# A change to a kernel

A Trainium2 kernel in raw Bass. Each change is traced through the code before it is run; then its result is given, and at the end why.

## The inputs

From the reference program:

~~~python
D_MODEL = 1024
BATCH = 1
SEQ = 1024
DEPTH = 1
N_MIXERS = 2
N_META = 16
CHUNK = 64
FRONT_PAD = CHUNK - N_META
MLSTM_HEADS = 4
MLSTM_DQK = 128
MLSTM_DV = 256
GLA_HEADS = 4
GLA_DK = 128
GLA_DV = 256
GLA_GATE_RANK = 16
GLA_TAU = 16.0
N_GROUPS = 4
EXPERTS_PER_GROUP = 8
N_EXPERTS = N_GROUPS * EXPERTS_PER_GROUP
TOP_K = 2
D_EXPERT = 512
MOE_BLOCK = 128
DEEPNORM_ALPHA = (2.0 * DEPTH) ** 0.25
DEEPNORM_BETA = (8.0 * DEPTH) ** -0.25
LN_EPS = 1e-5
NEG = -1e30
kernel_name = "hybrid_mlstm_gla_hier_moe_deepnorm"
~~~

The reference program's inputs, by name, type and shape:

~~~text
x: float32 [1, 1024, 1024]
meta_tokens: float32 [16, 1024]
l0_w_in: float32 [1024, 3080]
l0_b_gates: float32 [8]
l0_head_norm_w: float32 [1024]
l0_w_out: float32 [1024, 1024]
l0_ln1_g: float32 [1024]
l0_ln1_b: float32 [1024]
l0_w_group: float32 [1024, 4]
l0_b_group: float32 [4]
l0_w_router: float32 [1024, 32]
l0_b_router: float32 [32]
l0_w_gate: float32 [32, 1024, 512]
l0_w_up: float32 [32, 1024, 512]
l0_w_down: float32 [32, 512, 1024]
l0_ln2_g: float32 [1024]
l0_ln2_b: float32 [1024]
l1_w_in: float32 [1024, 3088]
l1_w_gate_up: float32 [16, 512]
l1_b_gate: float32 [512]
l1_head_norm_w: float32 [1024]
l1_w_out: float32 [1024, 1024]
l1_ln1_g: float32 [1024]
l1_ln1_b: float32 [1024]
l1_w_group: float32 [1024, 4]
l1_b_group: float32 [4]
l1_w_router: float32 [1024, 32]
l1_b_router: float32 [32]
l1_w_gate: float32 [32, 1024, 512]
l1_w_up: float32 [32, 1024, 512]
l1_w_down: float32 [32, 512, 1024]
l1_ln2_g: float32 [1024]
l1_ln2_b: float32 [1024]
~~~

## The kernel

This version passes the check below. Parts that the changes do not touch are left out, as marked.

~~~python
import concourse.bass as bass
from concourse import mybir
F32 = mybir.dt.float32
F32R = mybir.dt.float32r
BF16 = mybir.dt.bfloat16
I32 = mybir.dt.int32
U32 = mybir.dt.uint32
ALU = mybir.AluOpType
ACT = mybir.ActivationFunctionType
AX = mybir.AxisListType.X
P = 128
D = 1024
KC = D // P
NMETA = 16
T = 1040
L = 116
NT = 9
TP = L * NT
H = 4
DQ = 128
DV = 256
QSCALE = DQ ** -0.5
ALPHA = 2.0 ** 0.25
EPS = 1e-5
NEG = -1e30
GROUPS = 4
PER_GROUP = 8
NE = 32
FE = 512
FC = FE // P
PIECE = 4096
# ... lines 32 to 35 left out
def wait(eng, sem, value):
    if isinstance(value, int) and value <= 0:
        return
    eng.wait_ge(sem, value)
# ... lines 40 to 43 left out
def build(nc, hcat, w_in, b_gates, head_norm_w, w_out, ln1_g, ln1_b, w_group, b_group, w_router,
# ... lines 45 to 47 left out
    proj = nc.dram_tensor("proj", (TP, 3072), F32).ap()
# ... lines 49 to 62 left out
    raw = [at(f"raw{s}", [P, PIECE]) for s in range(3)]
    whi = [at(f"whi{s}", [P, PIECE], F32R) for s in range(2)]
    wlo = [at(f"wlo{s}", [P, PIECE], F32R) for s in range(2)]
    stream_end = cursor[0]
    ident = at("ident", [P, P])
    identb = at("identb", [P, L], BF16)
    maskb = at("maskb", [P, L], BF16)
    upto = at("upto", [P, L])
    beforeb = at("beforeb", [P, L], BF16)
    onesb = at("onesb", [P, P], BF16)
    ones = at("ones", [P, 2])
    selneg = at("selneg", [H, H, P])
    selpos = at("selpos", [H, H, P])
    hnw = at("hnw", [P, KC])
    wg_raw = at("wg_raw", [P, KC, 2 * H])
    wg_hi = at("wg_hi", [P, KC, 2 * H], F32R)
    wg_lo = at("wg_lo", [P, KC, 2 * H], F32R)
    bg = at("bg", [P, 2 * H])
    gts = at("gts", [P, NT, 2 * H])
    ga = at("ga", [P, NT, H])
    gb = at("gb", [P, NT, H])
    glf = at("glf", [P, NT, H])
# ... lines 85 to 90 left out
    wprev = at("wprev", [P, NT, H])
    bl = at("bl", [H, NT])
    mcar = at("mcar", [H, NT + 1])
    mcl = at("mcl", [H, 2 * NT])
    cm = at("cm", [H, NT, L])
    lg = at("lg", [P, NT, GROUPS + NE])
# ... lines 97 to 103 left out
    xhi = at("xhi", [P, KC, TP], F32R)
    xlo = at("xlo", [P, KC, TP], F32R)
    xt_at = cursor[0]
    xt = [at(f"xt{i}", [P, D]) for i in range(2)]
    stage = [at(f"stage{i}", [P, 512]) for i in range(3)]
# ... lines 109 to 111 left out
    qk = at("qk", [P, 2, H, DQ])
    vext = at("vext", [P, H, DV + 1])
    osig = at("osig", [P, H, DV])
    hres = at("hres", [P, D])
    qs = at("qs", [P, H, DQ])
    ks = at("ks", [P, H, DQ])
    qT = at("qT", [P, H * L])
    qsT = at("qsT", [P, H * L])
    kT = at("kT", [P, H * L])
    ew = at("ew", [P, H * L])
    sw = at("sw", [P, H * L])
    num = at("num", [P, H, DV + 1])
    cst = at("cst", [P, H, DV + 1])
    gt = at("gt", [P, H, DV])
    gated = at("gated", [P, H, DV])
    ohi = at("ohi", [P, KC, L], F32R)
    olo = at("olo", [P, KC, L], F32R)
    z1 = at("z1", [P, D])
    h1t = at("h1t", [P, D])
    h1T = at("h1T", [P, KC, L])
    g1 = at("g1", [P, D])
    b1 = at("b1", [P, D])
    wgr = at("wgr", [P, KC, GROUPS + NE])
    bgr = at("bgr", [P, GROUPS + NE])
# ... lines 136 to 192 left out
    ps = [nc.alloc_psum_tensor(f"bank{i}", [P, 512], F32) for i in range(8)]
    S = {}
    def sem(name):
# ... lines 196 to 201 stand in the diff
    scattered = [sem(f"scattered{s}") for s in range(2)]
    y_landed = [sem(f"y_landed{s}") for s in range(2)]
    out_stored = [sem(f"out_stored{s}") for s in range(2)]
    names = """params consts xT_mm x_hi x_lo gate_mm gate_l b_mm a_rows aT_mm m_rows mb_mm
        gate_exp hi_done lo_done blk_mm bank_free stored stage_free ones_ready sp_passed pool_passed
        qk_in v_in o_in h_in qs_done t_mm t_cp e_mm s_mm ew_done sw_done n_mm num_done u_mm
        c_done gt_done gated_done ot_mm o_hi o_lo y_mm z_done ln_done h1_done h1_stored ht_mm
        ht_cp lg_mm lg_done
        r_exp r_arg r_hot rk_mm r_rhs_done v_mm routed wts_stored wts_in
        index_ready xgT_mm xg_hi xg_lo g_mm silu_done u2_mm gu_done guT_mm g_hi g_lo y2_mm y_cp
# ... lines 212 to 221 stand in the diff
    G0 = 8
    def rows_load(eng, dst, src, s):
        eng.dma_start(dst[0:112], src[0:112]).then_inc(s, 16)
        eng.dma_start(dst[112:L], src[112:L]).then_inc(s, 16)
    block = nc.Block()
    block.__enter__()
# ... lines 228 to 238 stand in the diff
            wait(sp, N["xT_mm"], 2 * (n - 1))
            sp.dma_start(xt[n % 2][0:112, :], hcat[n * L:n * L + 112, :]).then_inc(xt_landed[n % 2], 16)
# ... lines 241 to 256 stand in the diff
        sp.wait_ge(N["stored"], 16 * 6 * NT)
        sp.wait_ge(N["gate_exp"], 1)
        sp.dma_start(g1[:], vec(ln1_g, P)).then_inc(N["params"], 16)
        sp.dma_start(b1[:], vec(ln1_b, P)).then_inc(N["params"], 16)
        sp.dma_start(wgr[:, :, 0:GROUPS], w_group.rearrange("(p k) n -> p k n", k=KC)).then_inc(N["params"], 16)
        sp.dma_start(wgr[:, :, GROUPS:], w_router.rearrange("(p k) n -> p k n", k=KC)).then_inc(N["params"], 16)
        sp.dma_start(bgr[:, 0:GROUPS], vec(b_group, P)).then_inc(N["params"], 16)
        sp.dma_start(bgr[:, GROUPS:], vec(b_router, P)).then_inc(N["params"], 16)
        def load_residual(c):
            rows = rows_of(sp, c)
            wait(sp, N["z_done"], c * 2)
            rows_load(sp, hres[0:L, :], hcat[rows, :], N["h_in"])
        def load_tile(c):
            rows = rows_of(sp, c)
            src = proj[rows, :]
            wait(sp, N["t_mm"], c * 3)
            sp.sem_inc(N["sp_passed"], 1)
            wait(sp, N["qs_done"], c * 2)
            rows_load(sp, qk[0:L].rearrange("p a h d -> p (a h d)"), src[:, 0:1024], N["qk_in"])
# ... lines 276 to 285 stand in the diff
        load_residual(NT - 1)
        sp.wait_ge(N["routed"], 1)
        pairs_m1 = sp.value_load(npm1[0:1, 0:1], min_val=NE // 2 - 1, max_val=ITEMS // 2 - 1)
        with sp.Fori(0, pairs_m1) as i:
# ... lines 290 to 310 left out
    def _(pool):
# ... lines 312 to 323 left out
        g.affine_select(out=upto[:], in_=upto[:], compare_op=ALU.is_ge, fill=0.0, base=0, pattern=[[1, L]], channel_multiplier=-1)
        g.affine_select(out=beforeb[:], in_=beforeb[:], compare_op=ALU.is_gt, fill=0.0, base=0, pattern=[[1, L]], channel_multiplier=-1)
        g.affine_select(out=maskb[:], in_=maskb[:], compare_op=ALU.is_ge, fill=NEG, base=0, pattern=[[1, L]], channel_multiplier=-1)
        g.affine_select(out=selpos[:], in_=selpos[:], compare_op=ALU.not_equal, fill=1.0, base=0, pattern=[[-1, H], [0, P]], channel_multiplier=1)
# ... lines 328 to 346 stand in the diff
            wait(pool, N["qk_in"], c * 32 + 32)
            wait(pool, N["t_mm"], c * 3)
            wait(pool, N["u_mm"], c * 4)
            cc = bass.ds(c, 1) if not isinstance(c, int) else slice(c, c + 1)
            wint = gexp[0:L, 0, cc, :].rearrange("p n h -> p (n h)").unsqueeze(2).to_broadcast([L, H, DQ])
            wsc = gexp[0:L, 2, cc, :].rearrange("p n h -> p (n h)").unsqueeze(2).to_broadcast([L, H, DQ])
            g.tensor_tensor(qs[0:L], qk[0:L, 0], wint, ALU.mult).then_inc(N["qs_done"], 1)
            g.tensor_tensor(ks[0:L], qk[0:L, 1], wsc, ALU.mult).then_inc(N["qs_done"], 1)
        def back(c):
            rows = rows_of(pool, c)
            wait(pool, N["ln_done"], c + 1)
            wait(pool, N["h1_stored"], c * 16)
            wait(pool, N["ht_mm"], c * 2)
            g.tensor_tensor(h1t[0:L, :], z1[0:L, :], g1[0:L, :], ALU.mult)
            pool.drain()
            g.tensor_tensor(h1t[0:L, :], h1t[0:L, :], b1[0:L, :], ALU.add).then_inc(N["h1_done"], 1)
            wait(pool, N["h1_done"], c + 1)
            pool.dma_start(h1_dram[rows, :], h1t[0:L, :]).then_inc(N["h1_stored"], 16)
# ... lines 365 to 374 stand in the diff
        g.iota(r_iota[:].bitcast(I32), [[1, P]], base=0, channel_multiplier=0)
# ... lines 376 to 393 left out
        def gather(j, b):
# ... lines 395 to 398 left out
            wait(pool, N["xgT_mm"], (j - 1) * 2 if not isinstance(j, int) or j > 1 else 0)
            pool.sem_inc(N["pool_passed"], 1)
            g.indirect_dma_start(xg[b][:], None, h1_dram[0:T, :], bass.IndirectOffsetOnAxis(tix[b][:].bitcast(U32), 0),
                                 bounds_check=last_token, oob_is_err=False).then_inc(gathered[b], 16)
        def scatter(j, b):
# ... lines 404 to 408 left out
            pool.sem_inc(N["pool_passed"], 1)
# ... lines 410 to 426 left out
        for n in range(NF):
# ... lines 428 to 432 left out
            g.tensor_tensor(zn[b][:], zn[b][:], b2[:], ALU.add).then_inc(N["f_out_done"], 1)
# ... lines 434 to 436 left out
            pool.wait_ge(out_stored[b], 16 * (NF // 2))
# ... lines 438 to 502 stand in the diff
                a.activation(num[0:L, h, :], ps[5 + h % 2][0:L, 0:DV + 1], ACT.Copy).then_inc(N["num_done"], 1)
        def tail(c):
# ... lines 505 to 511 stand in the diff
                wait(act, N["y_mm"], c * 2)
                a.activation(ohi[:, 4 * q:4 * q + 4, :], ps[q][:, 0:4 * L].rearrange("p (k t) -> p k t", k=4), ACT.Copy).then_inc(N["o_hi"], 1)
        def scale(c):
            wait(act, N["gt_done"], c + 1)
            wait(act, N["ot_mm"], c * 2)
            for h in range(H):
# ... lines 518 to 541 stand in the diff
                if q == 0:
                    wait(act, N["u2_mm"], j - 1)
                a.activation(xghi[b][:, 4 * q:4 * q + 4, :].rearrange("p k t -> p (k t)"), ps[q][:], ACT.Copy).then_inc(N["xg_hi"], 1)
        def mid(j):
            wait(act, N["g_mm"], j + 1)
            wait(act, N["gu_done"], j)
            a.activation(sg[:], ps[2][:], ACT.Silu).then_inc(N["silu_done"], 1)
            wait(act, N["guT_mm"], j + 1)
            wait(act, N["y2_mm"], j * 2)
            a.activation(ghi[:].rearrange("p k t -> p (k t)"), ps[4][:], ACT.Copy).then_inc(N["g_hi"], 1)
        def y_out(j, b):
            wait(act, scattered[b], (j - b) * 8)
            for q in range(2):
                wait(act, N["y2_mm"], j * 2 + (q + 1))
                a.activation(yt[b][:, q * 512:(q + 1) * 512], ps[5 + q][:], ACT.Copy).then_inc(N["y_cp"], 1)
        act.wait_ge(N["y_mm"], 2 * NT)
# ... lines 558 to 561 left out
        a.activation(r_s[0:L, 6, :], r_s[0:L, 5, :], ACT.Exp).then_inc(N["r_exp"], 1)
# ... lines 563 to 566 left out
        def item(j, b, last=False):
# ... lines 568 to 583 left out
        for n in range(NF):
# ... lines 585 to 587 left out
            a.activation(zz[b][:], hh[b][:], ACT.Copy, scale=ALPHA).then_inc(N["y0_done"], 1)
    @block.vector
    def _(dve):
        v = nc.vector
        tt, ts, stt = v.tensor_tensor, v.tensor_scalar, v.scalar_tensor_tensor
        def rsqrt(y, x, tmp):
# ... lines 594 to 599 left out
            for _ in range(3):
                tt(tmp, y, y, ALU.mult)
                dve.drain()
                stt(tmp, tmp, -0.5, x, ALU.mult, ALU.mult)
                dve.drain()
# ... lines 605 to 631 stand in the diff
        ts(gtmp[0:L], gtmp[0:L], 1.0, None, ALU.add).then_inc(N["gate_l"], 1)
        dve.wait_ge(N["gate_l"], 5)
        stt(glf[0:L], gts[0:L, :, H:2 * H], 0.0, gtmp[0:L], ALU.min, ALU.subtract).then_inc(N["a_rows"], 1)
        for g in range(2, 6):
            lo(g)
        dve.wait_ge(N["b_mm"], 1)
# ... lines 638 to 644 stand in the diff
        dve.wait_ge(N["aT_mm"], 3)
# ... lines 646 to 649 left out
        for n in range(NT):
            v.tensor_tensor_scan(cm[:, n, :], at_[:, n, :], at_[:, n, :], mcar[:, n:n + 1], ALU.max, ALU.max)
            dve.drain()
            tt(mcar[:, n + 1:n + 2], bl[:, n:n + 1], cm[:, n, L - 1:L], ALU.add)
# ... lines 654 to 660 stand in the diff
        dve.drain()
        mprev = gmc[:, :, 0:NT].rearrange("p h n -> p n h")
        mlast = gmc[:, :, NT:2 * NT].rearrange("p h n -> p n h")
        tt(garg[0:L, 0], mprev[0:L], gcm[0:L], ALU.subtract)
        stt(garg[0:L, 1], gb[0:L], -1.0, gcm[0:L], ALU.mult, ALU.subtract)
        tt(garg[0:L, 2], ga[0:L], mlast[0:L], ALU.subtract)
# ... lines 667 to 687 stand in the diff
                s = slice(4 * q, 4 * q + 4)
                tt(olo[:, s, :], ps[q][:, 0:4 * L].rearrange("p (k t) -> p k t", k=4), ohi[:, s, :].bitcast(F32), ALU.subtract).then_inc(N["o_lo"], 1)
        def head_norm(c):
            cc = slice(c, c + 1) if isinstance(c, int) else bass.ds(c, 1)
            wait(dve, N["num_done"], c * 4 + 4)
# ... lines 693 to 710 left out
            wait(dve, N["o_in"], c * 32 + 32)
# ... lines 712 to 724 stand in the diff
            dve.drain()
            v.bn_aggr(lmv[0:L, 0:2], lst[0:L, :, :].rearrange("p a b -> p (a b)"))
            dve.drain()
# ... lines 728 to 753 stand in the diff
        dve.wait_ge(N["lg_done"], NT)
        def over_last(ap, k):
            return ap.unsqueeze(2).to_broadcast([ap.shape[0], ap.shape[1], k])
# ... lines 757 to 796 left out
        tt(sc(5), sc(3), sc(2), ALU.subtract).then_inc(N["r_arg"], 1)
# ... lines 798 to 878 left out
        def xg_lo(j, b):
            for q in range(2):
# ... lines 881 to 890 stand in the diff
        xg_lo(0, 0)
        pairs_m1 = dve.value_load(npm1[0:1, 0:1], min_val=NE // 2 - 1, max_val=ITEMS // 2 - 1)
# ... lines 893 to 900 stand in the diff
        item(0, 0)
        item(1, 1)
        with dve.Fori(1, pairs_m1) as i:
# ... lines 904 to 908 left out
        for n in range(NF):
# ... lines 910 to 913 left out
            stt(zz[b][:], yy[b][:, 1, :], wts2[:, n, 1:2], zz[b][:], ALU.mult, ALU.add).then_inc(N["fsum_done"], 1)
# ... lines 915 to 921 left out
            ts(zz[b][:], zz[b][:], fmv[:, 0:1], fmv[:, 2:3], ALU.subtract, ALU.mult).then_inc(N["fnorm_done"], 1)
    @block.tensor
    def _(pe):
        t = nc.tensor
        def mm3(out, lh, ll, rh, rl, first, last):
            t.matmul(out, lh, rh, start=first, stop=False)
# ... lines 928 to 1062 stand in the diff
        t.matmul(ps[2][0:L, 0:NT * NE], onesb[0:L, 0:L], r_acum[0:L, 0:NT, :].rearrange("p n e -> p (n e)"), start=False, stop=True)
        t.matmul(ps[3][:, 0:NE], onesb[0:L, :], r_acum[0:L, NT, :], start=True, stop=True).then_inc(N["rk_mm"], 1)
# ... lines 1065 to 1068 left out
        def rows_T(j, b):
            wait(pe, gathered[b], (j - b) * 8 + 16)
            wait(pe, N["xg_lo"], j * 2)
            xv = xg[b][:].rearrange("p (m k) -> p k m", k=KC)
            for q in range(2):
                for k in range(4):
                    last = t.transpose(ps[q][:, k * P:(k + 1) * P], xv[:, 4 * q + k, :], ident[:])
# ... lines 1076 to 1082 stand in the diff
                    last = mm3(ps[bank][:], xghi[b][:, kk, :], xglo[b][:, kk, :], wh[:, kk, :], wl[:, kk, :], kk == 0, kk == KC - 1)
                return last
# ... lines 1085 to 1092 left out
            wait(pe, N["g_lo"], j)
            gv = gu[:].rearrange("p (m k) -> p k m", k=FC)
# ... lines 1095 to 1101 stand in the diff
            wl = wlo[2][:].rearrange("p (k n) -> p k n", k=FC)
            for q in range(2):
                c = slice(q * 512, (q + 1) * 512)
# ... lines 1105 to 1137 left out
~~~

## The check

Each version is built for the chip and then run in the instruction-level simulator with its race detector on. The run must end, and the outputs must be finite and agree with the reference within bounds. A version can fail by a data race, a semaphore race, a deadlock, NaN or inf, wrong values, a read of memory that it has not written, or a refusal by the build. The simulator fills memory that was never written with NaN and refuses most reads of bytes that still belong to an earlier tile.

## Change 1, to the kernel above

~~~diff
--- before.py
+++ after.py
@@ -196,6 +196,7 @@
         if name not in S:
             S[name] = nc.alloc_semaphore(name)
         return S[name]
+    first_landed = [sem(f"first_landed{s}") for s in range(2)]
     raw_landed = [sem(f"raw_landed{s}") for s in range(3)]
     xt_landed = [sem(f"xt_landed{s}") for s in range(2)]
     gathered = [sem(f"gathered{s}") for s in range(2)]
@@ -212,10 +213,10 @@
         ln2_in y0_done fsum_done fnorm_done f_out_done""".split()
     N = {n: sem(n) for n in names}
     def piece_src(g):
-        w, c = (w_in, g) if g < 6 else (w_out, g - 6)
+        w, c = (w_in, (4, 0, 1, 2, 3, 5)[g]) if g < 6 else (w_out, g - 6)
         return w[:, c * 512:(c + 1) * 512].rearrange("(p k) n -> p k n", k=KC)
     def landed_count(g):
-        return 16 * (g // 3 + 1)
+        return 16 * (g // 3 + (g % 3 > 0))
     gate_w = w_gate.rearrange("e (p k) n -> e p (k n)", k=KC)
     up_w = w_up.rearrange("e (p k) n -> e p (k n)", k=KC)
     down_w = w_down.rearrange("e (p k) n -> e p (k n)", k=FC)
@@ -228,11 +229,11 @@
     @block.sync
     def _(sp):
         def load_piece(g):
-            wait(sp, N["lo_done"], g - 2)
+            wait(sp, N["lo_done"], 2 * (g - 2))
             sp.dma_start(raw[g % 3][:].rearrange("p (k n) -> p k n", k=KC), piece_src(g)).then_inc(raw_landed[g % 3], 16)
         def load_expert(j, e, k):
             g_slot = (G0 + k) % 3
-            wait(sp, N["lo_done"], j * 3 + (G0 + k - 2))
+            wait(sp, N["lo_done"], j * 6 + 2 * (G0 + k - 2))
             src = (gate_w, up_w, down_w)[k]
             sp.dma_start(raw[g_slot][:], src[e, :, :] if isinstance(e, int) else src[bass.ds(e, 1), :, :].rearrange("e p n -> p (e n)")).then_inc(raw_landed[g_slot], 16)
         def load_x(n):
@@ -241,16 +242,18 @@
             sp.dma_start(xt[n % 2][112:L, :], hcat[n * L + 112:(n + 1) * L, :]).then_inc(xt_landed[n % 2], 16)
         load_x(0)
         load_x(1)
-        load_piece(0)
+        for part in range(2):
+            c = slice(part * 2048, (part + 1) * 2048)
+            sp.dma_start(raw[0][:, c].rearrange("p (k n) -> p k n", k=4), piece_src(0)[:, 4 * part:4 * part + 4, :]).then_inc(first_landed[part], 16)
         vec = lambda v, n: v.rearrange("(a n) -> a n", a=1).to_broadcast([n, v.shape[0]])
         sp.dma_start(wg_raw[:], w_in[:, 3072:3072 + 2 * H].rearrange("(p k) n -> p k n", k=KC)).then_inc(N["params"], 16)
         sp.dma_start(bg[:], vec(b_gates, P)).then_inc(N["params"], 16)
         sp.dma_start(hnw[:], head_norm_w.rearrange("(p k) -> p k", k=KC)).then_inc(N["params"], 16)
         for n in range(2, NT):
             load_x(n)
-            if n < 4:
-                load_piece(n - 1)
-        for g in range(3, 8):
+            if n == 4:
+                load_piece(1)
+        for g in range(2, 8):
             load_piece(g)
         for k in range(3):
             load_expert(0, 0, k)
@@ -276,10 +279,10 @@
             wait(sp, N["u_mm"], c * 4)
             for r0, r1 in ((0, 112), (112, L)):
                 sp.dma_start(vext[r0:r1, :, 0:DV], src[r0:r1, 1024:2048].rearrange("p (h d) -> p h d", h=H)).then_inc(N["v_in"], 16)
+            wait(sp, N["gt_done"], c)
+            rows_load(sp, osig[0:L].rearrange("p h d -> p (h d)"), src[:, 2048:3072], N["o_in"])
             if not (isinstance(c, int) and c == 0):
                 load_residual(c - 1)
-            wait(sp, N["gt_done"], c)
-            rows_load(sp, osig[0:L].rearrange("p h d -> p (h d)"), src[:, 2048:3072], N["o_in"])
         load_tile(0)
         with sp.Fori(1, NT) as c:
             load_tile(c)
@@ -328,19 +331,19 @@
         g.affine_select(out=selneg[:], in_=selneg[:], compare_op=ALU.not_equal, fill=-1.0, base=0, pattern=[[-1, H], [0, P]], channel_multiplier=1)
         pool.drain()
         g.memset(ones[:], 1.0).then_inc(N["consts"], 1)
-        def store_pair(i):
+        def store(u, s, col):
+            wait(pool, N["bank_free"], u + 4)
+            n = s[1]
+            pool.dma_start(proj[n * L:(n + 1) * L, col], stage[s[0]][0:L, :]).then_inc(N["stored"], 16)
+            wait(pool, N["stored"], u * 16 + 16)
+            pool.sem_inc(N["stage_free"], 1)
+        for n in range(NT):
+            store(n, (n % 3, n), slice(4 * 512, 5 * 512))
+        with pool.Fori(0, 2) as i:
             for pos in range(2 * NT):
-                sub, n = divmod(pos, NT)
-                s = pos % 3
-                wait(pool, N["bank_free"], i * 18 + (6 + pos + 1))
-                piece = i * 2 + sub
-                cols = slice(piece * 512, piece * 512 + 512) if isinstance(i, int) else bass.ds(piece * 512, 512)
-                pool.dma_start(proj[n * L:(n + 1) * L, cols], stage[s][0:L, :]).then_inc(N["stored"], 16)
-                wait(pool, N["stored"], i * 288 + 16 * (pos + 1))
-                pool.sem_inc(N["stage_free"], 1)
-        with pool.Fori(0, 2) as i:
-            store_pair(i)
-        store_pair(2)
+                store(i * 18 + (NT + pos), (pos % 3, pos % NT), bass.ds(pool.snap(i * 1024 + 512 * (pos // NT)), 512))
+        for n in range(NT):
+            store(5 * NT + n, (n % 3, n), slice(5 * 512, 6 * 512))
         pool.wait_ge(N["gate_exp"], 1)
         g.memset(vext[:, :, DV:DV + 1], 1.0).then_inc(N["ones_ready"], 1)
         def front(c):
@@ -365,10 +368,12 @@
         pool.wait_ge(N["params"], 16 * 9)
         front(0)
         front(1)
+        front(2)
         back(0)
-        with pool.Fori(2, NT) as i:
-            front(i)
+        with pool.Fori(2, NT - 1) as i:
+            front(i + 1)
             back(i - 1)
+        back(NT - 2)
         back(NT - 1)
         pool.wait_ge(N["lg_done"], NT)
         pool.wait_ge(N["h1_stored"], 16 * NT)
@@ -438,65 +443,76 @@
     @block.scalar
     def _(act):
         a = nc.scalar
-        act.sem_inc(N["bank_free"], 6)
+        act.sem_inc(N["bank_free"], 3)
         act.sem_inc(N["stage_free"], 3)
         def hi(g):
-            wait(act, raw_landed[g % 3], landed_count(g))
+            if g:
+                wait(act, raw_landed[g % 3], landed_count(g))
             wait(act, N["blk_mm"], NT * (g - 1))
-            if g < 6:
-                a.activation(whi[g % 2][:], raw[g % 3][:], ACT.Copy).then_inc(N["hi_done"], 1)
-            else:
-                for k in range(KC):
-                    last = a.activation(whi[g % 2][:, k * 512:(k + 1) * 512], raw[g % 3][:, k * 512:(k + 1) * 512], ACT.Copy, scale=hnw[:, k:k + 1])
+            for part in range(2):
+                if g == 0:
+                    act.wait_ge(first_landed[part], 16)
+                if g < 6:
+                    c = slice(part * 2048, (part + 1) * 2048)
+                    last = a.activation(whi[g % 2][:, c], raw[g % 3][:, c], ACT.Copy)
+                else:
+                    for k in range(4 * part, 4 * part + 4):
+                        c = slice(k * 512, (k + 1) * 512)
+                        last = a.activation(whi[g % 2][:, c], raw[g % 3][:, c], ACT.Copy, scale=hnw[:, k:k + 1])
                 last.then_inc(N["hi_done"], 1)
-        def x_hi(q):
-            n, half = divmod(q, 2)
-            act.wait_ge(N["xT_mm"], q + 1)
-            a.activation(xhi[:, 4 * half:4 * half + 4, n * L:(n + 1) * L], ps[q % 4][:, 0:4 * L].rearrange("p (k t) -> p k t", k=4), ACT.Copy).then_inc(N["x_hi"], 1)
+        def x_hi(n):
+            for q in (2 * n, 2 * n + 1):
+                half = q % 2
+                act.wait_ge(N["xT_mm"], q + 1)
+                a.activation(xhi[:, 4 * half:4 * half + 4, n * L:(n + 1) * L], ps[4 + q % 4][:, 0:4 * L].rearrange("p (k t) -> p k t", k=4), ACT.Copy).then_inc(N["x_hi"], 1)
+        def evac(u, s, func):
+            wait(act, N["blk_mm"], u + 1)
+            wait(act, N["stage_free"], u + 1)
+            a.activation(stage[s][0:L, :], ps[s][0:L, :], func).then_inc(N["bank_free"], 1)
+        x_hi(0)
+        hi(0)
+        x_hi(1)
         act.wait_ge(N["params"], 48)
         a.activation(wg_hi[:], wg_raw[:], ACT.Copy).then_inc(N["gate_l"], 1)
-        for q in range(2 * NT):
-            x_hi(q)
-            if q == 3:
-                hi(0)
-            if q == 9:
+        for n in range(NT):
+            if n + 2 < NT:
+                x_hi(n + 2)
+            if n == 4:
                 hi(1)
-        def evac_pair(i, func):
-            for pos in range(2 * NT):
-                sub, n = divmod(pos, NT)
-                wait(act, N["blk_mm"], i * 18 + (pos + 1))
-                wait(act, N["stage_free"], i * 18 + (pos + 1))
-                a.activation(stage[pos % 3][0:L, :], ps[pos % 6][0:L, :], func).then_inc(N["bank_free"], 1)
-                if n == NT - 1:
-                    yield sub
+            evac(n, n % 3, ACT.Sigmoid)
         act.wait_ge(N["gate_l"], 2)
         a.activation(gtmp[0:L], glf[0:L], ACT.Exp, scale=-1.0).then_inc(N["gate_l"], 1)
         act.wait_ge(N["gate_l"], 4)
         a.activation(gtmp[0:L], gtmp[0:L], ACT.Ln).then_inc(N["gate_l"], 1)
+        hi(2)
         for i in range(2):
-            for sub in evac_pair(i, ACT.Copy):
-                hi(2 * i + sub + 2)
-        for sub in evac_pair(2, ACT.Sigmoid):
-            hi(6 + sub)
+            for pos in range(2 * NT):
+                evac(NT + 18 * i + pos, pos % 3, ACT.Copy)
+                if pos % NT == NT - 1:
+                    hi(2 * i + 3 + pos // NT)
+        for n in range(NT):
+            evac(5 * NT + n, n % 3, ACT.Sigmoid)
         act.wait_ge(N["m_rows"], 2)
         a.activation(gexp[0:L], garg[0:L], ACT.Exp)
         a.activation(wprev[:], warg[:], ACT.Exp).then_inc(N["m_rows"], 1)
+        hi(7)
         def front(c):
             L3 = lambda t: t[:, 0:H * L]
             wait(act, N["t_mm"], c * 3 + 1)
             wait(act, N["s_mm"], c)
-            a.activation(L3(qT), ps[0][:, 0:H * L], ACT.Copy, scale=QSCALE).then_inc(N["t_cp"], 1)
+            a.activation(L3(qT), ps[4][:, 0:H * L], ACT.Copy, scale=QSCALE).then_inc(N["t_cp"], 1)
             wait(act, N["t_mm"], c * 3 + 2)
-            a.activation(L3(kT), ps[2][:, 0:H * L], ACT.Copy).then_inc(N["t_cp"], 1)
+            a.activation(L3(kT), ps[5][:, 0:H * L], ACT.Copy).then_inc(N["t_cp"], 1)
             wait(act, N["t_mm"], c * 3 + 3)
             wait(act, N["n_mm"], c * 4)
-            a.activation(L3(qsT), ps[1][:, 0:H * L], ACT.Copy).then_inc(N["t_cp"], 1)
+            a.activation(L3(qsT), ps[6][:, 0:H * L], ACT.Copy).then_inc(N["t_cp"], 1)
             wait(act, N["e_mm"], c + 1)
             wait(act, N["sw_done"], c)
             for h in range(H):
                 bias = ga[0:L, c, h:h + 1] if isinstance(c, int) else ga[0:L, bass.ds(c, 1), h:h + 1].rearrange("p n h -> p (n h)")
-                last = a.activation(ew[0:L, h * L:(h + 1) * L], ps[3][0:L, h * L:(h + 1) * L], ACT.Exp, bias=bias)
+                last = a.activation(ew[0:L, h * L:(h + 1) * L], ps[7][0:L, h * L:(h + 1) * L], ACT.Exp, bias=bias)
             last.then_inc(N["ew_done"], 1)
+        def copy_num(c):
             wait(act, N["gt_done"], c)
             for h in range(H):
                 wait(act, N["n_mm"], c * 4 + (h + 1))
@@ -505,7 +521,7 @@
             for q in range(2):
                 wait(act, N["ht_mm"], c * 2 + (q + 1))
                 wait(act, N["lg_mm"], c)
-                a.activation(h1T[:, 4 * q:4 * q + 4, :], ps[4 + q][:, 0:4 * L].rearrange("p (k t) -> p k t", k=4), ACT.Copy).then_inc(N["ht_cp"], 1)
+                a.activation(h1T[:, 4 * q:4 * q + 4, :], ps[2 + q][:, 0:4 * L].rearrange("p (k t) -> p k t", k=4), ACT.Copy).then_inc(N["ht_cp"], 1)
         def back_split(c):
             for q in range(2):
                 wait(act, N["ot_mm"], c * 2 + (q + 1))
@@ -518,24 +534,29 @@
                 last = a.activation(gated[0:L, h, :], gt[0:L, h, :], ACT.Copy, scale=ep[0:L, 5, h:h + 1])
             last.then_inc(N["gated_done"], 1)
         front(0)
+        copy_num(0)
         scale(0)
         front(1)
         back_split(0)
+        copy_num(1)
         scale(1)
         with act.Fori(2, NT) as i:
             front(i)
+            back_split(i - 1)
             tail(i - 2)
-            back_split(i - 1)
+            copy_num(i)
             scale(i)
+        back_split(NT - 1)
         tail(NT - 2)
-        back_split(NT - 1)
         tail(NT - 1)
         def hi_expert(j, k):
             slot = (G0 + k) % 3
-            wait(act, raw_landed[slot], j * 16 + 16 * ((G0 + k) // 3 + 1))
+            wait(act, raw_landed[slot], j * 16 + landed_count(G0 + k))
             used, per = ((N["g_mm"], 1), (N["u2_mm"], 1), (N["y2_mm"], 2))[k]
             wait(act, used, j * per)
-            a.activation(whi[k][:], raw[slot][:], ACT.Copy).then_inc(N["hi_done"], 1)
+            for part in range(2):
+                c = slice(part * 2048, (part + 1) * 2048)
+                a.activation(whi[k][:, c], raw[slot][:, c], ACT.Copy).then_inc(N["hi_done"], 1)
         def xg_hi(j, b):
             for q in range(2):
                 wait(act, N["xgT_mm"], j * 2 + (q + 1))
@@ -605,27 +626,33 @@
                 stt(y, tmp, 1.5, y, ALU.add, ALU.mult)
                 dve.drain()
         def lo(g):
-            wait(dve, N["hi_done"], g + 1)
-            if g < 6:
-                tt(wlo[g % 2][:], raw[g % 3][:], whi[g % 2][:].bitcast(F32), ALU.subtract).then_inc(N["lo_done"], 1)
-            else:
-                for k in range(KC):
-                    c = slice(k * 512, (k + 1) * 512)
-                    last = stt(wlo[g % 2][:, c], raw[g % 3][:, c], hnw[:, k:k + 1], whi[g % 2][:, c].bitcast(F32), ALU.mult, ALU.subtract)
+            for part in range(2):
+                wait(dve, N["hi_done"], 2 * g + part + 1)
+                if g < 6:
+                    c = slice(part * 2048, (part + 1) * 2048)
+                    last = tt(wlo[g % 2][:, c], raw[g % 3][:, c], whi[g % 2][:, c].bitcast(F32), ALU.subtract)
+                else:
+                    for k in range(4 * part, 4 * part + 4):
+                        c = slice(k * 512, (k + 1) * 512)
+                        last = stt(wlo[g % 2][:, c], raw[g % 3][:, c], hnw[:, k:k + 1], whi[g % 2][:, c].bitcast(F32), ALU.mult, ALU.subtract)
                 last.then_inc(N["lo_done"], 1)
+        def x_lo(n):
+            for q in (2 * n, 2 * n + 1):
+                half = q % 2
+                dve.wait_ge(N["x_hi"], q + 1)
+                cols = (slice(None), slice(4 * half, 4 * half + 4), slice(n * L, (n + 1) * L))
+                tt(xlo[cols], ps[4 + q % 4][:, 0:4 * L].rearrange("p (k t) -> p k t", k=4), xhi[cols].bitcast(F32), ALU.subtract).then_inc(N["x_lo"], 1)
+        x_lo(0)
+        lo(0)
+        x_lo(1)
         dve.wait_ge(N["gate_l"], 1)
         tt(wg_lo[:], wg_raw[:], wg_hi[:].bitcast(F32), ALU.subtract).then_inc(N["gate_mm"], 1)
-        for q in range(2 * NT):
-            n, half = divmod(q, 2)
-            dve.wait_ge(N["x_hi"], q + 1)
-            cols = (slice(None), slice(4 * half, 4 * half + 4), slice(n * L, (n + 1) * L))
-            tt(xlo[cols], ps[q % 4][:, 0:4 * L].rearrange("p (k t) -> p k t", k=4), xhi[cols].bitcast(F32), ALU.subtract).then_inc(N["x_lo"], 1)
-            if q == 3:
-                lo(0)
-            if q == 9:
+        for n in range(2, NT):
+            x_lo(n)
+            if n == 6:
                 lo(1)
         dve.wait_ge(N["gate_mm"], 2)
-        tt(gts[0:L], ps[6][0:L, 0:NT * 2 * H].rearrange("p (n g) -> p n g", n=NT), bg[0:L].unsqueeze(1).to_broadcast([L, NT, 2 * H]), ALU.add)
+        tt(gts[0:L], ps[3][0:L, 0:NT * 2 * H].rearrange("p (n g) -> p n g", n=NT), bg[0:L].unsqueeze(1).to_broadcast([L, NT, 2 * H]), ALU.add)
         dve.drain()
         stt(glf[0:L], gts[0:L, :, H:2 * H], -1.0, gts[0:L, :, H:2 * H], ALU.mult, ALU.max).then_inc(N["gate_l"], 1)
         dve.wait_ge(N["gate_l"], 3)
@@ -638,7 +665,6 @@
         v.tensor_copy(gb[0:L].rearrange("p n h -> p (n h)"), ps[6][0:L, 0:NT * H])
         dve.drain()
         tt(ga[0:L], gts[0:L, :, 0:H], gb[0:L], ALU.subtract).then_inc(N["a_rows"], 1)
-        lo(6)
         dve.wait_ge(N["aT_mm"], 1)
         v.tensor_copy(at_[:, 0:4, :].rearrange("p n t -> p (n t)"), ps[6][0:H, 0:4 * L])
         v.tensor_copy(at_[:, 4:8, :].rearrange("p n t -> p (n t)"), ps[7][0:H, 0:4 * L]).then_inc(N["aT_mm"], 1)
@@ -654,7 +680,7 @@
             dve.drain()
         v.tensor_copy(mcl[:, 0:NT], mcar[:, 0:NT])
         v.tensor_copy(mcl[:, NT:2 * NT], cm[:, :, L - 1:L].rearrange("p n o -> p (n o)")).then_inc(N["m_rows"], 1)
-        lo(7)
+        lo(6)
         dve.wait_ge(N["mb_mm"], 1)
         v.tensor_copy(gcm[0:L].rearrange("p n h -> p (n h)"), ps[6][0:L, 0:NT * H])
         v.tensor_copy(gmc[:].rearrange("p h n -> p (h n)"), ps[7][:, 0:H * 2 * NT])
@@ -667,21 +693,23 @@
         tt(warg[:], mprev, mlast, ALU.subtract).then_inc(N["m_rows"], 1)
         dve.wait_ge(N["m_rows"], 3)
         ts(gexp[0:L, 0], gexp[0:L, 0], QSCALE, None, ALU.mult).then_inc(N["gate_exp"], 1)
+        lo(7)
         v.memset(cst[:], 0.0).then_inc(N["c_done"], 1)
         def front(c):
-            cc = slice(c, c + 1) if isinstance(c, int) else bass.ds(c, 1)
             wait(dve, N["s_mm"], c + 1)
             wait(dve, N["ew_done"], c + 1)
             wait(dve, N["n_mm"], c * 4)
             tt(sw[0:L, :], ps[4][0:L, 0:H * L], ew[0:L, :], ALU.mult).then_inc(N["sw_done"], 1)
+        def state(c):
+            cc = slice(c, c + 1) if isinstance(c, int) else bass.ds(c, 1)
             dve.drain()
             for h in range(H):
                 wait(dve, N["u_mm"], c * 4 + (h + 1))
-                stt(cst[:, h, :], cst[:, h, :], wprev[:, cc, h:h + 1].rearrange("p n h -> p (n h)"), ps[7][:, 0:DV + 1], ALU.mult, ALU.add).then_inc(N["c_done"], 1)
+                stt(cst[:, h, :], cst[:, h, :], wprev[:, cc, h:h + 1].rearrange("p n h -> p (n h)"), ps[(7, 0)[h % 2]][:, 0:DV + 1], ALU.mult, ALU.add).then_inc(N["c_done"], 1)
         def tail(c):
             wait(dve, N["lg_mm"], c + 1)
             cc = slice(c, c + 1) if isinstance(c, int) else bass.ds(c, 1)
-            tt(lg[0:L, cc, :].rearrange("p n g -> p (n g)"), ps[6][0:L, 0:GROUPS + NE], bgr[0:L, :], ALU.add).then_inc(N["lg_done"], 1)
+            tt(lg[0:L, cc, :].rearrange("p n g -> p (n g)"), ps[5][0:L, 0:GROUPS + NE], bgr[0:L, :], ALU.add).then_inc(N["lg_done"], 1)
         def back_split(c):
             for q in range(2):
                 wait(dve, N["o_hi"], c * 2 + (q + 1))
@@ -712,13 +740,14 @@
             for h in range(H):
                 last = stt(gt[0:L, h, :], num[0:L, h, 0:DV], bmv[0:L, h, 0:1], osig[0:L, h, :], ALU.subtract, ALU.mult)
             last.then_inc(N["gt_done"], 1)
-        def back(c):
-            wait(dve, N["h_in"], c * 32 + 32)
-            wait(dve, N["h1_done"], c)
-            for q in range(2):
-                s = slice(q * 512, (q + 1) * 512)
-                wait(dve, N["y_mm"], c * 2 + (q + 1))
-                stt(z1[0:L, s], hres[0:L, s], ALPHA, ps[2 + q][0:L, :], ALU.mult, ALU.add).then_inc(N["z_done"], 1)
+        def residual(c, q):
+            s = slice(q * 512, (q + 1) * 512)
+            if q == 0:
+                wait(dve, N["h_in"], c * 32 + 32)
+                wait(dve, N["h1_done"], c)
+            wait(dve, N["y_mm"], c * 2 + (q + 1))
+            stt(z1[0:L, s], hres[0:L, s], ALPHA, ps[2 + q][0:L, :], ALU.mult, ALU.add).then_inc(N["z_done"], 1)
+        def norm(c):
             dve.drain()
             for q in range(2):
                 v.bn_stats(lst[0:L, q, :], z1[0:L, q * 512:(q + 1) * 512])
@@ -728,26 +757,37 @@
             rsqrt(lmv[0:L, 2:3], lmv[0:L, 1:2], lmv[0:L, 3:4])
             ts(z1[0:L, :], z1[0:L, :], lmv[0:L, 0:1], lmv[0:L, 2:3], ALU.subtract, ALU.mult).then_inc(N["ln_done"], 1)
         front(0)
+        state(0)
         head_norm(0)
         dve.wait_ge(N["params"], 16 * 9)
         front(1)
         back_split(0)
+        residual(0, 0)
+        state(1)
         head_norm(1)
-        back(0)
+        residual(0, 1)
+        norm(0)
         with dve.Fori(2, NT) as i:
             front(i)
+            back_split(i - 1)
             tail(i - 2)
-            back_split(i - 1)
+            residual(i - 1, 0)
+            state(i)
             head_norm(i)
-            back(i - 1)
+            residual(i - 1, 1)
+            norm(i - 1)
+        back_split(NT - 1)
         tail(NT - 2)
-        back_split(NT - 1)
-        back(NT - 1)
+        residual(NT - 1, 0)
+        residual(NT - 1, 1)
+        norm(NT - 1)
         tail(NT - 1)
         def lo_expert(j, k):
             slot = (G0 + k) % 3
-            wait(dve, N["hi_done"], j * 3 + (G0 + k + 1))
-            tt(wlo[k][:], raw[slot][:], whi[k][:].bitcast(F32), ALU.subtract).then_inc(N["lo_done"], 1)
+            for part in range(2):
+                c = slice(part * 2048, (part + 1) * 2048)
+                wait(dve, N["hi_done"], j * 6 + (2 * (G0 + k) + part + 1))
+                tt(wlo[k][:, c], raw[slot][:, c], whi[k][:, c].bitcast(F32), ALU.subtract).then_inc(N["lo_done"], 1)
         lo_expert(0, 0)
         lo_expert(0, 1)
         dve.wait_ge(N["r_arg"], 1)
@@ -881,10 +921,11 @@
                 wait(dve, N["xg_hi"], j * 2 + (q + 1))
                 s = slice(4 * q, 4 * q + 4)
                 tt(xglo[b][:, s, :].rearrange("p k t -> p (k t)"), ps[q][:], xghi[b][:, s, :].rearrange("p k t -> p (k t)").bitcast(F32), ALU.subtract).then_inc(N["xg_lo"], 1)
-        def mid(j):
+        def times_up(j):
             wait(dve, N["silu_done"], j + 1)
             wait(dve, N["u2_mm"], j + 1)
             tt(gu[:], sg[:], ps[3][:], ALU.mult).then_inc(N["gu_done"], 1)
+        def hidden_lo(j):
             wait(dve, N["g_hi"], j + 1)
             tt(glo[:].rearrange("p k t -> p (k t)"), ps[4][:], ghi[:].rearrange("p k t -> p (k t)").bitcast(F32), ALU.subtract).then_inc(N["g_lo"], 1)
         lo_expert(0, 2)
@@ -893,8 +934,10 @@
         def item(j, b, last=False):
             if not last:
                 lo_expert(j + 1, 0)
+            times_up(j)
+            if not last:
                 xg_lo(j + 1, 1 - b)
-            mid(j)
+            hidden_lo(j)
             if not last:
                 lo_expert(j + 1, 1)
                 lo_expert(j + 1, 2)
@@ -928,135 +971,167 @@
             t.matmul(out, lh, rl, start=False, stop=False)
             return t.matmul(out, ll, rh, start=False, stop=last)
         pe.wait_ge(N["consts"], 1)
-        for n in range(NT):
+        def x_T(n):
             pe.wait_ge(xt_landed[n % 2], 32 * (n // 2 + 1))
             xv = xt[n % 2][:].rearrange("p (m k) -> p k m", k=KC)
             for half in range(2):
                 q = 2 * n + half
                 wait(pe, N["x_lo"], q - 3)
                 for k in range(4):
-                    last = t.transpose(ps[q % 4][:, k * L:(k + 1) * L], xv[0:L, 4 * half + k, :], ident[0:L, 0:L])
+                    last = t.transpose(ps[4 + q % 4][:, k * L:(k + 1) * L], xv[0:L, 4 * half + k, :], ident[0:L, 0:L])
                 last.then_inc(N["xT_mm"], 1)
-        pe.wait_ge(N["gate_mm"], 1)
-        pe.wait_ge(N["x_lo"], 2 * NT)
-        for n in range(NT):
+        def project(u, n, s, slot):
+            wh = whi[slot][:].rearrange("p (k n) -> p k n", k=KC)
+            wl = wlo[slot][:].rearrange("p (k n) -> p k n", k=KC)
+            wait(pe, N["bank_free"], u + 1)
             c = slice(n * L, (n + 1) * L)
             for k in range(KC):
-                last = mm3(ps[6][0:L, n * 8:(n + 1) * 8], xhi[:, k, c], xlo[:, k, c], wg_hi[:, k, :], wg_lo[:, k, :], k == 0, k == KC - 1)
-        last.then_inc(N["gate_mm"], 1)
-        def project(i, sub):
-            wait(pe, N["lo_done"], i * 2 + (sub + 1))
-            wh = whi[sub][:].rearrange("p (k n) -> p k n", k=KC)
-            wl = wlo[sub][:].rearrange("p (k n) -> p k n", k=KC)
+                last = mm3(ps[s][0:L, :], xhi[:, k, c], xlo[:, k, c], wh[:, k, :], wl[:, k, :], k == 0, k == KC - 1)
+            last.then_inc(N["blk_mm"], 1)
+        def gates(n):
+            c = slice(n * L, (n + 1) * L)
+            for k in range(KC):
+                last = mm3(ps[3][0:L, n * 8:(n + 1) * 8], xhi[:, k, c], xlo[:, k, c], wg_hi[:, k, :], wg_lo[:, k, :], k == 0, k == KC - 1)
+            if n == NT - 1:
+                last.then_inc(N["gate_mm"], 1)
+        x_T(0)
+        x_T(1)
+        for n in range(NT):
+            pe.wait_ge(N["x_lo"], 2 * n + 2)
+            if n == 0:
+                pe.wait_ge(N["lo_done"], 2)
+            project(n, n, n % 3, 0)
+            if n == 0:
+                pe.wait_ge(N["gate_mm"], 1)
+            gates(n)
+            if n + 2 < NT:
+                x_T(n + 2)
+        with pe.Fori(0, 2) as i:
+            for pos in range(2 * NT):
+                if pos % NT == 0:
+                    wait(pe, N["lo_done"], i * 4 + 2 * (2 + pos // NT))
+                project(i * 18 + (NT + pos), pos % NT, pos % 3, 1 - pos // NT)
+        def sums_of_log_f():
+            pe.wait_ge(N["a_rows"], 1)
+            t.matmul(ps[6][0:L, 0:NT * H], upto[0:L, :], glf[0:L].rearrange("p n h -> p (n h)"), start=True, stop=True).then_inc(N["b_mm"], 1)
+        def a_by_head_0():
+            pe.wait_ge(N["a_rows"], 2)
+            for n in range(8):
+                last = t.transpose(ps[6 + n // 4][0:H, (n % 4) * L:(n % 4 + 1) * L], ga[0:L, n, :], ident[0:L, 0:L])
+            last.then_inc(N["aT_mm"], 1)
+        def a_by_head_1():
+            pe.wait_ge(N["aT_mm"], 2)
+            t.transpose(ps[6][0:H, 0:L], ga[0:L, 8, :], ident[0:L, 0:L])
             for n in range(NT):
-                pos = sub * NT + n
-                wait(pe, N["bank_free"], i * 18 + (pos + 1))
-                c = slice(n * L, (n + 1) * L)
-                for k in range(KC):
-                    last = mm3(ps[pos % 6][0:L, :], xhi[:, k, c], xlo[:, k, c], wh[:, k, :], wl[:, k, :], k == 0, k == KC - 1)
-                last.then_inc(N["blk_mm"], 1)
-        with pe.Fori(0, 2) as i:
-            project(i, 0)
-            project(i, 1)
-        pe.wait_ge(N["a_rows"], 1)
-        t.matmul(ps[6][0:L, 0:NT * H], upto[0:L, :], glf[0:L].rearrange("p n h -> p (n h)"), start=True, stop=True).then_inc(N["b_mm"], 1)
-        project(2, 0)
-        pe.wait_ge(N["a_rows"], 2)
-        for n in range(8):
-            last = t.transpose(ps[6 + n // 4][0:H, (n % 4) * L:(n % 4 + 1) * L], ga[0:L, n, :], ident[0:L, 0:L])
-        last.then_inc(N["aT_mm"], 1)
-        pe.wait_ge(N["aT_mm"], 2)
-        t.transpose(ps[6][0:H, 0:L], ga[0:L, 8, :], ident[0:L, 0:L])
+                last = t.matmul(ps[6][0:H, 480 + n:481 + n], glf[0:L, n, :], ones[0:L, 0:1], start=True, stop=True)
+            last.then_inc(N["aT_mm"], 1)
+        def maxima():
+            pe.wait_ge(N["m_rows"], 1)
+            for n in range(NT):
+                t.transpose(ps[6][0:L, n * H:(n + 1) * H], cm[:, n, :], ident[0:H, 0:H])
+            for h in range(H):
+                last = t.matmul(ps[7][:, h * 2 * NT:(h + 1) * 2 * NT], selpos[:, h, :], mcl[:], start=True, stop=True)
+            last.then_inc(N["mb_mm"], 1)
+        pe.wait_ge(N["lo_done"], 12)
+        between = {0: sums_of_log_f, 1: a_by_head_0, 2: a_by_head_1, 6: maxima}
         for n in range(NT):
-            last = t.matmul(ps[6][0:H, 480 + n:481 + n], glf[0:L, n, :], ones[0:L, 0:1], start=True, stop=True)
-        last.then_inc(N["aT_mm"], 1)
-        project(2, 1)
-        pe.wait_ge(N["m_rows"], 1)
-        for n in range(NT):
-            t.transpose(ps[6][0:L, n * H:(n + 1) * H], cm[:, n, :], ident[0:H, 0:H])
-        for h in range(H):
-            last = t.matmul(ps[7][:, h * 2 * NT:(h + 1) * 2 * NT], selpos[:, h, :], mcl[:], start=True, stop=True)
-        last.then_inc(N["mb_mm"], 1)
-        def front(c, i):
+            if n in between:
+                between[n]()
+            project(5 * NT + n, n, n % 3, 1)
+        def transposes(c):
             wait(pe, N["qk_in"], c * 32 + 32)
-            wait(pe, N["o_lo"], i * 2 - 2)
-            wait(pe, N["z_done"], i * 2 - 2)
-            for h in range(H):
-                last = t.transpose(ps[0][:, h * L:(h + 1) * L], qk[0:L, 0, h, :], ident[0:L, 0:L])
+            wait(pe, N["sw_done"], c)
+            wait(pe, N["num_done"], c * 4)
+            for h in range(H):
+                last = t.transpose(ps[4][:, h * L:(h + 1) * L], qk[0:L, 0, h, :], ident[0:L, 0:L])
             last.then_inc(N["t_mm"], 1)
             for h in range(H):
-                last = t.transpose(ps[2][:, h * L:(h + 1) * L], qk[0:L, 1, h, :], ident[0:L, 0:L])
+                last = t.transpose(ps[5][:, h * L:(h + 1) * L], qk[0:L, 1, h, :], ident[0:L, 0:L])
             last.then_inc(N["t_mm"], 1)
             wait(pe, N["qs_done"], c * 2 + 2)
             for h in range(H):
-                last = t.transpose(ps[1][:, h * L:(h + 1) * L], qs[0:L, h, :], ident[0:L, 0:L])
+                last = t.transpose(ps[6][:, h * L:(h + 1) * L], qs[0:L, h, :], ident[0:L, 0:L])
             last.then_inc(N["t_mm"], 1)
+        def scores(c):
+            wait(pe, N["c_done"], c * 4 + 1)
             for h in range(H):
                 rhs = cm[:, c, :] if isinstance(c, int) else cm[:, bass.ds(c, 1), :].rearrange("p n t -> p (n t)")
-                out_h = ps[3][0:L, h * L:(h + 1) * L]
+                out_h = ps[7][0:L, h * L:(h + 1) * L]
                 t.matmul(out_h, identb[0:L, :], maskb[0:L, :], start=True, stop=False)
                 last = t.matmul(out_h, selneg[:, h, 0:L], rhs, start=False, stop=True)
             last.then_inc(N["e_mm"], 1)
             wait(pe, N["t_cp"], c * 3 + 2)
-            wait(pe, N["ht_cp"], i * 2 - 4)
-            wait(pe, N["sw_done"], c)
             for h in range(H):
                 last = t.matmul(ps[4][0:L, h * L:(h + 1) * L], kT[:, h * L:(h + 1) * L], qT[:, h * L:(h + 1) * L], start=True, stop=True)
             last.then_inc(N["s_mm"], 1)
+        def attend(c):
             wait(pe, N["sw_done"], c + 1)
             wait(pe, N["t_cp"], c * 3 + 3)
             wait(pe, N["v_in"], c * 32 + 32)
+            wait(pe, N["lg_done"], c - 2)
+            wait(pe, N["o_lo"], c * 2)
             if isinstance(c, int) and c == 0:
                 pe.wait_ge(N["ones_ready"], 1)
-            wait(pe, N["lg_done"], i - 2)
             for h in range(H):
                 wait(pe, N["num_done"], c * 4 + (h - 1))
-                wait(pe, N["c_done"], c * 4 + 1)
                 t.matmul(ps[5 + h % 2][0:L, 0:DV + 1], sw[0:L, h * L:(h + 1) * L], vext[0:L, h, :], start=True, stop=False)
                 t.matmul(ps[5 + h % 2][0:L, 0:DV + 1], qsT[:, h * L:(h + 1) * L], cst[:, h, :], start=False, stop=True).then_inc(N["n_mm"], 1)
-                wait(pe, N["c_done"], c * 4 + (h + 1))
-                t.matmul(ps[7][:, 0:DV + 1], ks[0:L, h, :], vext[0:L, h, :], start=True, stop=True).then_inc(N["u_mm"], 1)
-        def tail(c, i):
-            wait(pe, N["num_done"], i * 4 + 4)
-            wait(pe, N["h1_done"], c + 1)
-            hv = h1t[:].rearrange("p (m k) -> p k m", k=KC)
-            for q in range(2):
-                for k in range(4):
-                    last = t.transpose(ps[4 + q][:, k * L:(k + 1) * L], hv[0:L, 4 * q + k, :], ident[0:L, 0:L])
-                last.then_inc(N["ht_mm"], 1)
-            wait(pe, N["ht_cp"], c * 2 + 2)
-            for k in range(KC):
-                last = t.matmul(ps[6][0:L, 0:GROUPS + NE], h1T[:, k, :], wgr[:, k, :], start=k == 0, stop=k == KC - 1)
-            last.then_inc(N["lg_mm"], 1)
-        def back(c, i):
+                wait(pe, N["c_done"], c * 4 + h)
+                t.matmul(ps[(7, 0)[h % 2]][:, 0:DV + 1], ks[0:L, h, :], vext[0:L, h, :], start=True, stop=True).then_inc(N["u_mm"], 1)
+        def gated_T(c):
             wait(pe, N["gated_done"], c + 1)
-            wait(pe, N["t_cp"], i * 3 + 3)
-            wait(pe, N["ew_done"], i + 1)
+            wait(pe, N["c_done"], c * 4 + 5)
             gv = gated[:].rearrange("p h d -> p (h d)").rearrange("p (m k) -> p k m", k=KC)
             for q in range(2):
                 for k in range(4):
                     last = t.transpose(ps[q][:, k * L:(k + 1) * L], gv[0:L, 4 * q + k, :], ident[0:L, 0:L])
                 last.then_inc(N["ot_mm"], 1)
+        def tail(c, i):
+            wait(pe, N["h1_done"], c + 1)
+            hv = h1t[:].rearrange("p (m k) -> p k m", k=KC)
+            for q in range(2):
+                for k in range(4):
+                    last = t.transpose(ps[2 + q][:, k * L:(k + 1) * L], hv[0:L, 4 * q + k, :], ident[0:L, 0:L])
+                last.then_inc(N["ht_mm"], 1)
+            wait(pe, N["ht_cp"], c * 2 + 2)
+            wait(pe, N["t_cp"], i * 3 + 3)
+            wait(pe, N["num_done"], c * 4 + 8 if isinstance(c, int) and c >= NT - 2 else 0)
+            for k in range(KC):
+                last = t.matmul(ps[5][0:L, 0:GROUPS + NE], h1T[:, k, :], wgr[:, k, :], start=k == 0, stop=k == KC - 1)
+            last.then_inc(N["lg_mm"], 1)
+        def out_half(c, q):
             wait(pe, N["o_lo"], c * 2 + 2)
-            for q in range(2):
-                wh = whi[q][:].rearrange("p (k n) -> p k n", k=KC)
-                wl = wlo[q][:].rearrange("p (k n) -> p k n", k=KC)
-                for k in range(KC):
-                    last = mm3(ps[2 + q][0:L, :], ohi[:, k, :], olo[:, k, :], wh[:, k, :], wl[:, k, :], k == 0, k == KC - 1)
-                last.then_inc(N["y_mm"], 1)
-        pe.wait_ge(N["bank_free"], 6 + 6 * NT)
+            wait(pe, N["z_done"], c * 2 + q - 1)
+            wh = whi[q][:].rearrange("p (k n) -> p k n", k=KC)
+            wl = wlo[q][:].rearrange("p (k n) -> p k n", k=KC)
+            for k in range(KC):
+                last = mm3(ps[2 + q][0:L, :], ohi[:, k, :], olo[:, k, :], wh[:, k, :], wl[:, k, :], k == 0, k == KC - 1)
+            last.then_inc(N["y_mm"], 1)
+        pe.wait_ge(N["bank_free"], 3 + 6 * NT)
         pe.wait_ge(N["gate_exp"], 1)
-        pe.wait_ge(N["lo_done"], G0)
-        front(0, 0)
-        front(1, 1)
-        back(0, 1)
+        transposes(0)
+        scores(0)
+        attend(0)
+        transposes(1)
+        scores(1)
+        gated_T(0)
+        pe.wait_ge(N["lo_done"], 2 * G0)
+        out_half(0, 0)
+        attend(1)
+        out_half(0, 1)
         pe.wait_ge(N["params"], 16 * 9)
         with pe.Fori(2, NT) as i:
-            front(i, i)
+            transposes(i)
+            scores(i)
+            gated_T(i - 1)
             tail(i - 2, i)
-            back(i - 1, i)
+            out_half(i - 1, 0)
+            attend(i)
+            out_half(i - 1, 1)
+        gated_T(NT - 1)
         tail(NT - 2, NT - 1)
-        back(NT - 1, NT - 1)
+        out_half(NT - 1, 0)
+        out_half(NT - 1, 1)
         tail(NT - 1, NT - 1)
         pe.wait_ge(N["r_hot"], 1)
         t.matmul(ps[2][0:L, 0:NT * NE], beforeb[0:L, :], r_a[0:L, 0:NT, :].rearrange("p n e -> p (n e)"), start=True, stop=False)
@@ -1076,7 +1151,7 @@
                 last.then_inc(N["xgT_mm"], 1)
         def item(j, b, last_item=False):
             def up_or_gate(k, bank):
-                wait(pe, N["lo_done"], j * 3 + (G0 + k + 1))
+                wait(pe, N["lo_done"], j * 6 + 2 * (G0 + k + 1))
                 wh = whi[k][:].rearrange("p (k n) -> p k n", k=KC)
                 wl = wlo[k][:].rearrange("p (k n) -> p k n", k=KC)
                 for kk in range(KC):
@@ -1095,7 +1170,7 @@
             for k in range(FC):
                 last = t.transpose(ps[4][:, k * P:(k + 1) * P], gv[:, k, :], ident[:])
             last.then_inc(N["guT_mm"], 1)
-            wait(pe, N["lo_done"], j * 3 + (G0 + 3))
+            wait(pe, N["lo_done"], j * 6 + 2 * (G0 + 3))
             wait(pe, N["g_lo"], j + 1)
             wait(pe, N["y_cp"], j * 2)
             wh = whi[2][:].rearrange("p (k n) -> p k n", k=FC)
~~~

### Trace

1. Hunks in order.
- New `first_landed`; `piece_src` order (4,0,1,2,3,5); new `landed_count`; `lo_done` counts doubled.
- SP: piece 0 loaded in halves, piece 1 after x tile 4, `osig` load before the residual load.
- Pool: `store(u, s, col)`; `front` one chunk further ahead.
- ACT: `bank_free` starts at 3; `hi` in halves; `x_hi` on banks 4 to 7; `evac` on banks 0 to 2; banks renamed in `front` and `tail`; `copy_num` split out; loop reordered.
- DVE: `lo` in halves, `x_lo`, gates in bank 3, `lo(6)`/`lo(7)` moved, `front`/`state` and `residual`/`norm` split, logits read from bank 5, update banks 7/0, `times_up`/`hidden_lo`.
- PE: interleaved projection; `transposes`, `scores`, `attend`, `gated_T`, `tail`, `out_half` with new banks and waits.

2. Landing counts. Slot 0 gets pieces 3, 6, 9 on `raw_landed[0]`: `landed_count` gives 16, 32, 48. Slot 1 gets 1, 4, 7, 10: 16, 32, 48, 64. Slot 2 gets 2, 5, 8: 16, 32, 48. Piece 0 uses one `first_landed` semaphore per half, each waited at 16. Counts agree.

3. Weight slots. `hi(g)` waits `blk_mm` 9(g-1), so piece g-2 has left `whi[g % 2]`. `load_piece(3)` waits `lo_done` 2, which is both halves of `lo(0)`. PE uses slot 0 for piece 0, then `1 - pos // NT`: 1, 0, 1, 0, and 1 for piece 5. It waits 2, 4, 6, 8, 10, 12. Columns `i*1024 + 512*(pos//NT)` give 0, 512, 1024, 1536 for pieces 1 to 4, matching the order tuple.

4. Projection banks. Is u always on bank u % 3? 9 and 18 are multiples of 3, so yes. `project(u)` waits `bank_free` u+1; starting from 3, that is evac u-3 finished. `store` waits u+4, which is evac u; `evac` waits `stage_free` u+1, which is store u-3. The total `stored` is 54 × 16, what SP waits for.

5. Startup cycle? PE does `x_T(0)`, `x_T(1)`, then block 0 after `lo_done` 2, then `gate_mm` 1. ACT reaches `wg_hi` after `x_hi(1)`; DVE reaches `wg_lo` after `x_lo(1)`. ACT `x_hi(2)` needs `x_T(2)`, issued after `gates(0)`, and evac 0 follows. At n = 4 ACT runs `x_hi(6)` before `hi(1)`, and SP has issued piece 1 after `load_x(4)`, which needs `xT_mm` 6. No cycle appears. `x_T` waits `x_lo` q-3, protecting banks 4 to 7.

6. Gate chain in the last piece. PE waits `lo_done` 12; DVE runs `lo(2)` to `lo(5)` before `b_mm`. `maxima` needs `m_rows` 1, raised before `lo(6)`. ACT evacuates all blocks, then waits `m_rows` 2 and raises 3; `hi(7)` follows, and `lo(7)` follows `gate_exp`. `hi(7)` needs `blk_mm` 54, already met. SP's expert loads wait 12, 14, 16, all reached without SP's later work.

7. Attention banks 4, 6, 7, 0. `transposes(c)` waits `sw_done` c (bank 4 read) and `num_done` 4c (banks 5 and 6 read). E goes to bank 7 after `c_done` 4c+1, so the previous update is consumed. Updates alternate 7, 0, 7, 0; the wait `c_done` 4c+h means head h-2 was consumed. Bank 0's earlier tenant is `gated_T(c-1)`, whose last reader is `o_lo` 2c, waited in `attend`. `gated_T(c)` waits `c_done` 4c+5, all four heads. These are ordered.

8. Banks 2 and 3. `tail(i-2)` waits `h1_done` i-1, which follows Pool's `ln_done` wait and hence `norm(i-2)`, after both residual reads. `out_half` comes after PE's own `ht_cp` wait. Ordered.

9. Bank 5 has three tenants: k transposes, logits, and even-head numerators. PE loop order is `transposes(i)`, `scores(i)`, `gated_T(i-1)`, `tail(i-2, i)`, `out_half(i-1, 0)`, `attend(i)`. `tail` writes `ps[5][0:L, 0:GROUPS + NE]` after `t_cp` 3i+3, so kT has been copied. DVE's `tail(i-2)` then reads columns 0 to 35 and raises `lg_done` to i-1. Next `attend(i)`, h = 0, writes `ps[5][0:L, 0:257]`. Which wait separates that write from the DVE read?

10. `attend` has `wait(pe, N["lg_done"], c - 2)`. With c = i = 2 the value is 0, while the logits of chunk 0 make `lg_done` 1. With i = 5 it is 3, while the read just requested, chunk 3, gives 4. With i = 8 it is 6 against 7. The wait is one short on every trip. The value suited the old `front(c, i)`, which ran before `tail(i-2)` and only had to clear chunk i-3.

11. Does another wait between `tail(i-2)` and that write cover it? DVE order is `front(i)`, `back_split(i-1)`, `tail(i-2)`, `residual(i-1, 0)`, `state(i)`.
- `sw_done` i+1 is from `front(i)`, and `o_lo` 2i from `back_split(i-1)`; both precede the logit read on DVE.
- `out_half(i-1, 0)` waits `z_done` 2i-3, already reached in the previous trip.
- `num_done` 4i-1 and `c_done` 4i belong to chunk i-1.
- `v_in` comes from SP after `u_mm` 4i and `qs_done`, neither downstream of this read.
- `t_cp` 3i+3 is ACT's copying.

Nothing PE waits on follows the DVE read. The 24 matmuls of `out_half` give it time, but time is not an ordering. The Trainium skill's PSUM page says that TensorE writing and VectorE reading one bank and quadrant must be kept apart by a semaphore, since the hardware does not arbitrate. Here even the bytes overlap.

12. Epilogue. `tail(NT-1)` writes bank 5 after `h1_done` 9, which follows `norm(8)`, itself after DVE `tail(7)`. That pair is ordered; the loop trips are not.

13. Remaining places. Pool `front(i+1)` needs `u_mm` 4(i+1) from `attend(i)`, which needs `back(i-2)`, done one trip earlier; no cycle. Residual i-1 is loaded in `load_tile(i)` after `gt_done` i and `z_done` 2(i-1), both reachable. Expert counts j*6 + 2(G0+k)+part+1 match two increments per expert matrix. The ACT and PE order inside `item` is partly left out, so `times_up` against unseen lines is not judged.

14. Forecast. Counts, columns and the absence of a cycle hold on the printed lines. The fault is in bank 5: the logit read by DVE and the numerator write by PE in the chunk loop have no order, first at i = 2. Values would probably survive the usual timing, so the race detector is expected to report it as a data race first.

Verdict before the run: it fails with a data race (chance of passing: 9 in 100).

### Result

The version failed with a data race.

~~~text
PsumBankConflict: PSUM bank conflict (core 0): PE WRITE(bank5) and the earlier DVE READ(bank5) both use PSUM bank 5, partitions 0-31, and nothing orders them: the earlier instruction is DVE instruction #180 and engine PE is only synchronized with DVE instructions through #179.
Prior Instruction I-2199 : DVE TensorTensor out=[dt.float32@lg_85_set:R[DVE_tmp_2206][[324, 116], [1, 36]]] in=[dt.float32@bank5_set:[[512, 116], [1, 36]], dt.float32@bgr_123_set:[[36, 116], [1, 36]]] op=AluOpType.add  update:S[lg_done]++1
Current Instruction I-4647 :  PE Matmult wait:S[num_done]>=R[PE_tmp_4644] out=[dt.float32@bank5_set:[[512, 116], [1, 257]]] in=[dt.float32@vext_101_set:[[1028, 116], [1, 257]], dt.float32@sw_110_set:[[464, 116], [1, 116]]] start_tensor_calc=True stop_tensor_calc=False tile_size=(128, 128) tile_position=(0, 0) 
~~~

## Trying a fix

Steps 9 to 11 found it: PE's `n_mm` write races DVE #180, the `lg_done` add; PE is ordered only through #179. `attend` must wait for `c - 1`. Also, `tail(NT - 1, NT - 1)` waits for `num_done` 40, but only `H * NT` = 36 increments exist.

~~~diff
--- before.py
+++ after.py
@@ -1069,5 +1069,5 @@
             wait(pe, N["t_cp"], c * 3 + 3)
             wait(pe, N["v_in"], c * 32 + 32)
-            wait(pe, N["lg_done"], c - 2)
+            wait(pe, N["lg_done"], c - 1)
             wait(pe, N["o_lo"], c * 2)
             if isinstance(c, int) and c == 0:
@@ -1096,5 +1096,5 @@
             wait(pe, N["ht_cp"], c * 2 + 2)
             wait(pe, N["t_cp"], i * 3 + 3)
-            wait(pe, N["num_done"], c * 4 + 8 if isinstance(c, int) and c >= NT - 2 else 0)
+            wait(pe, N["num_done"], H * NT if isinstance(c, int) and c >= NT - 2 else 0)
             for k in range(KC):
                 last = t.matmul(ps[5][0:L, 0:GROUPS + NE], h1T[:, k, :], wgr[:, k, :], start=k == 0, stop=k == KC - 1)
~~~

In trip i, `lg_done` i-1 is raised by the logit add of `tail(i-2)`, so the numerator write follows it. DVE reaches that add without `attend(i)`: scores, transposes and logits all come earlier on PE, so no cycle arises. The last tail now waits for 36, a count that `copy_num` reaches. The remaining risk lies in the expert stage, where `times_up` moved among lines partly left out. Chance of passing: 84 in 100.

The patched version passed the check.

The run confirms both hunks together: the race is gone and the last `tail` no longer asks for a count that is never reached. The wait for 36 was not tested alone, and the patched version was not run on a chip. The patch cures the fault. It makes the numerator writes of `attend` wait for the logit read, and the last `tail` wait for `num_done` 36 instead of 40; no part of the change is undone.

## Why change 1 failed

Two engines on one bank and quadrant need an order between their accesses: the later one must wait for an increment that the earlier access makes, or for one that is ordered after that access. The Trainium skill's PSUM page asks for a semaphore guard by bank and quadrant. Before the change logits sat in `ps[6]`, and `front` ran before `tail`, so `i - 2` covered the logit read of the trip before.

On a chip the results would suffer if the two met: PSUM does not arbitrate, raises `PSUM_COLLISION`, and readers mostly get wrong data.

The second fault has its own rule: a wait above a semaphore's final total is never met.

The trace in hindsight. Steps 9 to 11 decided it: the `lg_done` wait is one short, and `o_lo` stops just before the read.

Step 14 is false in its first word: "Counts, columns and the absence of a cycle hold on the printed lines", but one count does not hold: the `num_done` wait of the last `tail(NT - 1, NT - 1)`. PE would wait for ever there (not run, since the race came first). Step 12 recounted `h1_done` at that place but passed over this wait.

Step 13 left the unseen `item` lines unjudged; the patched version ran through them and passed.

To carry over. When a PSUM tenant moves to another bank, or the wait that clears its reader moves to another place in the loop, recount that wait for the new order, and check every wait, those of the epilogue included, against the semaphore's final total.
